# A change to a kernel

A Trainium2 kernel in raw Bass. Each change is traced through the code before it is run; then its result is given, and at the end why.

## The inputs

From the reference program:

~~~python
D_MODEL = 2048
BATCH = 1
SEQ = 256
DEPTH = 1
CTX_LEN = 256
GRID_W = 64
N_BRANCH = 4
BRANCH_W = D_MODEL // N_BRANCH
GROUP_W = 128
N_GROUPS = BRANCH_W // GROUP_W
N_IN_SLICES = 8
IN_W = N_IN_SLICES * BRANCH_W
POOL_WINDOWS = (2, 4, 8, 16)
CHUNK = 128
CONV_W = 4
LRU_C = 8.0
NA_HEADS = N_GROUPS
NA_HEAD_DIM = GROUP_W
NA_WIN_R = 8
NA_WIN_C = 16
D_FF = -(-(8 * D_MODEL) // (3 * 256)) * 256
EPS = 1e-6
NEG_INF = -1e30
kernel_name = "hybrid_pool_sgu_rglru_natten_gated_merge"
_drawn_inputs = setup_inputs
def setup_inputs(seed: int = 0) -> dict:
    key = jax.random.key(seed)
    ks = jax.random.split(key, 32)
    f32 = jnp.float32
    D = D_MODEL
    def nrm(k, shape, std):
        return jax.random.normal(k, shape, f32) * std
    a_c = jax.random.uniform(ks[21], (DEPTH, 2, BRANCH_W), f32, 0.9, 0.999)
    a_base = a_c ** (1.0 / LRU_C)
    return {
        "x": nrm(ks[0], (BATCH, SEQ, D), 1.0),
        "c": nrm(ks[1], (BATCH, D), 1.0),
        "ctx": nrm(ks[2], (BATCH, CTX_LEN, D), 1.0),
        "c_ctx": nrm(ks[3], (D,), 1.0),
        "w_mod": nrm(ks[4], (DEPTH, D, 6 * D), 0.5 * D ** -0.5),
        "b_mod": nrm(ks[5], (DEPTH, 6 * D), 0.02),
        "g_mix": 1.0 + nrm(ks[6], (DEPTH, D), 0.02),
        "g_ffn": 1.0 + nrm(ks[7], (DEPTH, D), 0.02),
        "g_final": 1.0 + nrm(ks[8], (D,), 0.02),
        "w_in": nrm(ks[9], (DEPTH, D, IN_W), D ** -0.5),
        "w_pool": nrm(ks[10], (DEPTH, N_GROUPS, GROUP_W, GROUP_W), GROUP_W ** -0.5),
        "pool_scale": 1.0 + nrm(ks[11], (DEPTH, BRANCH_W), 0.1),
        "gmlp_ln_g": 1.0 + nrm(ks[12], (DEPTH, BRANCH_W), 0.02),
        "w_sp": nrm(ks[13], (DEPTH, N_GROUPS, CHUNK, CHUNK), CHUNK ** -0.5),
        "b_sp": 1.0 + nrm(ks[14], (DEPTH, N_GROUPS, CHUNK), 0.1),
        "conv_w": nrm(ks[15], (DEPTH, CONV_W, BRANCH_W), CONV_W ** -0.5),
        "conv_b": nrm(ks[16], (DEPTH, BRANCH_W), 0.02),
        "w_rg": nrm(ks[17], (DEPTH, 2, N_GROUPS, GROUP_W, GROUP_W), GROUP_W ** -0.5),
        "b_rg": nrm(ks[18], (DEPTH, 2, BRANCH_W), 0.1),
        "w_ig": nrm(ks[19], (DEPTH, 2, N_GROUPS, GROUP_W, GROUP_W), GROUP_W ** -0.5),
        "b_ig": nrm(ks[20], (DEPTH, 2, BRANCH_W), 0.1),
        "lru_lam": jnp.log(a_base) - jnp.log1p(-a_base),
        "rpb": nrm(ks[22], (DEPTH, NA_HEADS, 2 * NA_WIN_R - 1, 2 * NA_WIN_C - 1), 0.1),
        "w_branch": nrm(ks[23], (DEPTH, N_BRANCH, BRANCH_W, D), BRANCH_W ** -0.5),
        "w_gate": nrm(ks[24], (DEPTH, D, N_BRANCH, D), D ** -0.5),
        "w_out": nrm(ks[25], (DEPTH, D, D), D ** -0.5),
        "w_ffn_gate": nrm(ks[26], (DEPTH, D, D_FF), D ** -0.5),
        "w_ffn_up": nrm(ks[27], (DEPTH, D, D_FF), D ** -0.5),
        "w_ffn_down": nrm(ks[28], (DEPTH, D_FF, D), D_FF ** -0.5),
    }
def setup_inputs(seed=0):
    import zlib
    import numpy as np
    out = dict(_drawn_inputs(seed))
    spreads = {}
    factors = {'g_mix': 5.79,
     'g_ffn': 33.597,
     'g_final': 23.021,
     'pool_scale': 14.576,
     'gmlp_ln_g': 67.16,
     'b_sp': 14.015,
     'b_rg': 23.971,
     'b_ig': 20.673,
     'rpb': 200.0,
     'conv_b': 10.387}
    for name, (base, spread) in spreads.items():
        noise = np.random.default_rng([zlib.crc32(name.encode()), seed]).standard_normal(out[name].shape)
        drawn = base * np.exp(spread * noise) if base else spread * noise
        out[name] = __import__('jax').numpy.asarray(drawn.astype(out[name].dtype))
    for name, factor in factors.items():
        out[name] = (out[name] * factor).astype(out[name].dtype)
    return out
~~~

## The kernel

This version passes the check below. Parts that the changes do not touch are left out, as marked.

~~~python
from contextlib import ExitStack
import numpy as np
import concourse.bass as bass
from concourse import mybir
F32 = mybir.dt.float32
F32R = mybir.dt.float32r
ALU = mybir.AluOpType
ACT = mybir.ActivationFunctionType
AX_X = mybir.AxisListType.X
P = 128
D = 2048
T = 256
KT = D // P
BW = 512
G4 = BW // P
NB = 4
DFF = 5632
FC = DFF // BW
RING = 4
PC = 2 * BW
GRID = 64
WIN_R, WIN_C = 8, 16
POOL_WINDOWS = (2, 4, 8, 16)
PAD = 8
ZW = T + 2 * PAD
CONV = 4
LW = T + CONV
EPS = 1e-6
MASKED = -1e30
NDR = 7
PITCH = 128
START = [("mod", 0, j) for j in range(16)]
for _q in range(3):
    for _j in range(16):
        if _j in (1, 5):
            START.append(("keys", _q, _j // 5))
        START.append(("mod", _q + 1, _j))
START += [("keys", 3, 0), ("keys", 3, 1)]
MOD_RING = 7
WIN0 = 0
MIX0 = WIN0 + 8 * 8
BLK = NB * 8 + NB * 2
OUT0 = MIX0 + 4 * BLK
FFN0 = OUT0 + 4 * 8
LOOP0 = FFN0 + 16
PRE0 = LOOP0 + (FC - 2) * 24
LAST0 = PRE0 + 24
ENDING = [(FC - 2, 0), (FC - 2, 1), (FC - 1, 0), (FC - 1, 1), (FC - 2, 2), (FC - 1, 2), (FC - 2, 3), (FC - 1, 3)]
S_POOL, S_U, S_V, S_LRU, S_LG, S_Q, S_K, S_VAL = range(8)
WIN_ORDER = (S_K, S_VAL, S_Q, S_LRU, S_POOL, S_V, S_U, S_LG)
PA_BMOD, PA_GMIX, PA_GFFN = 0, 96, 112
PB_PS, PB_CW, PB_CB, PB_BR, PB_BI, PB_LAM = 0, 4, 20, 24, 32, 40
PB_N = 48
CST_MASK, CST_N = 128, 192
ATT_A, ATT_B = 32, 49
POOL_AT = (58, 60, 62, 64)
SMALL_MM = 67
MOD2_0, EARLY, MOD_TILES = 24, 3, 3 * KT
MOD_AT = [[t for t in range(MOD_TILES) if 2 + t * (BLK - 2) // MOD_TILES == w] for w in range(BLK)]
LRU_AT = (71, 77, 83, 88)
class Own:
    def __init__(self, eng, sem):
        self.eng, self.sem, self.n, self.i, self.per = eng, sem, 0, None, 0
    def did(self, ins):
        ins.then_inc(self.sem, 1)
        self.n += 1
        return ins
    def wait(self, back=0):
        n = self.n - back
        self.eng.wait_ge(self.sem, n if self.i is None else n + self.i * self.per)
    def enter(self, i, first, per):
        self.i, self.per, self.n0 = i, per, self.n
        self.n -= first * per
    def leave(self, first, count):
        assert self.n + first * self.per - self.n0 == self.per, (self.n + first * self.per - self.n0, self.per)
        self.i = None
        self.n = self.n0 + count * self.per
def build(nc, x, c, ctx, c_ctx, w_mod, b_mod, g_mix, g_ffn, g_final, w_in, w_pool, pool_scale,
          gmlp_ln_g, w_sp, b_sp, conv_w, conv_b, w_rg, b_rg, w_ig, b_ig, lru_lam, rpb,
          w_branch, w_gate, w_out, w_ffn_gate, w_ffn_up, w_ffn_down, cst, rc, out):
    ctxs = ExitStack()
    with ctxs:
        def sb(name, shape, dt=F32):
            return ctxs.enter_context(nc.sbuf_tensor(name, shape, dt))
        def sem(name):
            return ctxs.enter_context(nc.semaphore(name))
        RAW = sb("RAW", [P, RING, PC])
        HI = sb("HI", [P, RING, PC], F32R)
        LO = sb("LO", [P, RING, PC], F32R)
        H = sb("H", [P, 2, KT, 2, T], F32R)
        HX = H[:, 1, :, :, :]
        Y = H[:, 0, :, :, :]
        HID = H[:, 0, 0:G4, :, :]
        HIDL = H[:, 0, G4:2 * G4, :, :]
        SCF = sb("SCF", [P, 2, KT])
        CST = sb("CST", [P, CST_N])
        IDENT = CST[:, 0:P]
        PA = sb("PA", [P, P])
        PB = sb("PB", [P, PB_N])
# ... lines 100 to 103 left out
        EPSC = sb("EPSC", [P, 1])
        ST = sb("ST", [P, 64])
        LRC = sb("LRC", [P, 8, 8])
        MR = sb("MR", [P, 2, BW])
        ACCM = sb("ACCM", [P, 2, BW])
        ATT = sb("ATT", [P, 8704])
        XT = ATT[:, 0:8192].rearrange("p (s k t) -> p s k t", s=2, k=KT)
        PAROW = ATT[:, 8192:8320]
        PBROW = ATT[0:PB_N, 8320:8448]
        RP = ATT[0:NB * NDR, 8448:8576]
        KTT = ATT[:, 0:2048].rearrange("p (h t) -> p h t", h=G4)
        VAL = ATT[:, 2048:4096].rearrange("p (s n) -> p s n", s=4)
        QT = ATT[:, 4096:5120].rearrange("p (h t) -> p h t", h=G4)
        TB = ATT[:, 5120:6656].rearrange("p (h j n) -> p h j n", h=G4, j=6)
        PT = ATT[:, 6656:8704].rearrange("p (h j t) -> p h j t", h=2, j=4)
        S4 = ATT[:, 0:4096].rearrange("p (n e) -> p n e", n=NB)
        MG = ATT[:, 4096:8192].rearrange("p (f e) -> p f e", f=4)
        LT = ATT[:, 4096:8192].rearrange("p (u a e) -> p u a e", u=2, a=4)
        ACC = ATT[:, 0:4096].rearrange("p (n e) -> p n e", n=4)
        SG = ATT[:, 4096:5120]
        TG = ATT[:, 5120:6144]
        HD = ATT[:, 6144:7168]
        BR = sb("BR", [P, 12896])
        XTOK = BR[:, 0:8192].rearrange("p (s n) -> p s n", s=4)
        MROW = BR[:, 8192:9216]
        RAWX = BR[:, 9216:12288].rearrange("p (s e) -> p s e", s=3)
        CROW = BR[0:2 * KT, 8192:8320]
        SCP = BR[:, 12288:12800].rearrange("p (k n) -> p k n", k=KT)
        PICK = BR[:, 12800:12802]
        LP = BR[:, 0:2080].rearrange("p (g s w) -> p g s w", g=G4, s=2)
        LG = BR[:, 2080:3104]
        RC = BR[:, 2080:3104].rearrange("p (g t) -> p g t", g=G4)
        U = BR[:, 3104:4128].rearrange("p (g t) -> p g t", g=G4)
        V = BR[:, 4128:5152].rearrange("p (s n) -> p s n", s=2)
        ZP = BR[:, 5152:6240].rearrange("p (g w) -> p g w", g=G4)
        Z = BR[:, 6240:7264].rearrange("p (b e) -> p b e", b=2)
        YF = BR[:, 7264:8288].rearrange("p (g t) -> p g t", g=G4)
        PR = BR[:, 6240:8288].rearrange("p (u e) -> p u e", u=4)
        SW = BR[:, 8288:11360].rearrange("p (m n) -> p m n", m=24)
        WSPT = BR[:, 11360:11872].rearrange("p (g n) -> p g n", g=G4)
        LNG = BR[:, 11872:12384]
        BSP = BR[:, 12384:12896]
        HS = BR[:, 11360:11616]
        XM = BR[:, 0:4096].rearrange("p (s n) -> p s n", s=2)
        XMT = BR[:, 4096:8192].rearrange("p (k t) -> p k t", k=KT)
        DIAG = BR[:, 4096:6144].rearrange("p (k n) -> p k n", k=KT)
        ACCG = BR[:, 4096:6144].rearrange("p (m n) -> p m n", m=4)
        MR4 = BR[:, 8192:10240].rearrange("p (s e) -> p s e", s=4)
        ACCB = BR[:, 10368:11904].rearrange("p (s e) -> p s e", s=3)
        JUNK = ATT[:, 8192:8704]
        TMP = ATT[:, 7168:8192].rearrange("p (s n) -> p s n", s=2)
        DG = ATT[:, 7168:7424].rearrange("p (s n) -> p s n", s=2)
        GROW = (MR[:, 0, :], MR[:, 1, :], ACCM[:, 0, :], ACCM[:, 1, :])
        GROWS = (MR.rearrange("p s e -> p (s e)"), ACCM.rearrange("p s e -> p (s e)"))
        GFB = BR[:, 10368:12416]
        ONES = BR[:, 10240:10240 + P]
        OTOK = ATT[:, 0:4096].rearrange("p (n s e) -> p n s e", n=4, s=2)
        ps = ctxs.enter_context(nc.psum_tensor("ps", [P, 8, BW], F32))
        def pair(b):
            return ps[:, b:b + 2, :]
        def mod_raw(p):
            slot = p % MOD_RING
            extra = (MR.rearrange("p s e -> p (s e)"), ACCM.rearrange("p s e -> p (s e)"), RAW[:, 2, :], RAW[:, 3, :])
            return RAWX[:, slot, :] if slot < 3 else extra[slot - 3]
        def flat(ap):
            return ap.rearrange("p (b e) -> p b e", b=2)
        toeplitz = nc.dram_tensor("toeplitz_rows", [NB * NDR * GRID * PITCH], F32, kind="Internal").ap()
        landed = [sem(f"piece_landed{s}") for s in range(RING)]
        mod1_landed = [sem(f"mod1_landed{s}") for s in range(MOD_RING)]
        keys_landed = [sem(f"keys_landed{s}") for s in range(2)]
        hi_done = sem("hi_done")
        lo_done = sem("lo_done")
        used = sem("piece_used")
        own_a, own_v = sem("act_own"), sem("dve_own")
        S = {}
        def s(name):
            if name not in S:
                S[name] = sem(name)
            return S[name]
        def view(w):
            return w.rearrange("(q t p) n -> p q t n", t=2, p=P)
        v_mod, v_in, v_out = view(w_mod[0]), view(w_in[0]), view(w_out[0])
        v_gate = w_gate[0].rearrange("(q t p) b n -> p q t (b n)", t=2, p=P)
        v_branch = w_branch[0].rearrange("b (q t p) n -> p (b q) t n", t=2, p=P)
        v_fg, v_fu, v_fd = view(w_ffn_gate[0]), view(w_ffn_up[0]), view(w_ffn_down[0])
        block = ctxs.enter_context(nc.Block())
        @block.sync
        def _(sp):
            def mod_piece(p, view, q, col):
                if p >= MOD_RING:
                    sp.wait_ge(s("mod1_used"), p - MOD_RING + 1)
                sp.dma_start(mod_raw(p).rearrange("p (t n) -> p t n", t=2),
                             view[:, q, :, col:col + BW]).then_inc(mod1_landed[p % MOD_RING], 16)
            def key_piece(p):
                if p >= 2:
                    sp.wait_ge(lo_done, p - 2 + 1 + 4)
                sp.dma_start(RAW[:, p % 2, :].rearrange("p (t n) -> p t n", t=2),
                             v_in[:, p, :, S_K * BW:(S_K + 1) * BW]).then_inc(keys_landed[p % 2], 16)
            def piece(p, j, view, q, col):
                sp.wait_ge(lo_done, p + 1)
                sp.dma_start(RAW[:, j % RING, :].rearrange("p (t n) -> p t n", t=2),
                             view[:, q, :, bass.ds(col, BW)]).then_inc(landed[j % RING], 16)
            sp.dma_start(CROW[0:KT, :], c[0].rearrange("(a n) -> a n", n=P)).then_inc(s("crow_in"), 16)
            sp.dma_start(CROW[KT:2 * KT, :], c_ctx.rearrange("(a n) -> a n", n=P)).then_inc(s("crow_in"), 16)
            sp.dma_start(CST[:, :], cst).then_inc(s("cst_in"), 16)
            tokens = (ctx[0, 0:P, :], ctx[0, P:T, :], x[0, 0:P, :], x[0, P:T, :])
            for k in range(4):
                sp.dma_start(XTOK[:, k, :], tokens[k]).then_inc(s(f"tokens{k}"), 16)
            for kind, q, j in START:
                if kind == "mod":
                    mod_piece(16 * q + j, v_mod, j % 8, (1 - j // 8) * D + q * BW)
                else:
                    key_piece(2 * q + j)
            sp.wait_ge(s("mod1_used"), 64)
            sp.wait_ge(lo_done, 8 + 4)
            for n, sl in enumerate(WIN_ORDER):
                if n == 0:
                    continue
                for j in range(8):
                    piece(WIN0 + 8 * n + j, j, v_in, j, sl * BW)
            def gates(f, base):
                with sp.Fori(0, NB) as n:
                    for j in range(8):
                        piece(base + n * 8 + j, j, v_gate, j, n * D + f * BW)
            def branches(f, base):
                for j in range(8):
                    piece(base + 32 + j, j, v_branch, j, f * BW)
            with sp.Fori(0, 4) as f:
                gates(f, MIX0 + f * BLK)
                branches(f, MIX0 + f * BLK)
            with sp.Fori(0, 4) as n:
                for j in range(8):
                    piece(OUT0 + n * 8 + j, j, v_out, j, n * BW)
            for j in range(8):
                piece(FFN0 + j, j, v_fg, j, 0)
            for j in range(8):
                piece(FFN0 + 8 + j, j, v_fu, j, 0)
            with sp.Fori(1, FC - 1) as m:
                base = LOOP0 - 24 + m * 24
                for j in range(8):
                    piece(base + j, j, v_fg, j, m * BW)
                for j in range(8):
                    sp.wait_ge(lo_done, base + 8 + j + 1)
                    sp.dma_start(RAW[:, j % RING, :].rearrange("p (t n) -> p t n", t=2),
                                 v_fd[:, bass.ds(m * 2 - 2 + j % 2, 1), :, j // 2 * BW:j // 2 * BW + BW])\
                        .then_inc(landed[j % RING], 16)
                for j in range(8):
                    piece(base + 16 + j, j, v_fu, j, m * BW)
            for j in range(8):
                piece(PRE0 + j, j, v_fg, j, (FC - 1) * BW)
            for j in range(8):
                piece(PRE0 + 8 + j, j, v_fu, j, (FC - 1) * BW)
            for i, (m, n) in enumerate(ENDING):
                for j in range(2):
                    piece(PRE0 + 16 + 2 * i + j, 2 * i + j, v_fd, 2 * m + j, n * BW)
            for half in range(2):
                for t in range(2):
                    sp.wait_ge(s(f"rows_done{t}"), half + 1)
                    cols = slice(half * D // 2, (half + 1) * D // 2)
                    sp.dma_start(out[0, t * P:(t + 1) * P, cols].rearrange("p (n e) -> p n e", n=2),
                                 OTOK[:, 2 * half:2 * half + 2, t, :]).then_inc(s(f"stored{t}"), 16)
            for t in range(2):
                sp.wait_ge(s(f"stored{t}"), 32)
        @block.gpsimd
        def _(pool):
            rows = [(PAROW, 0, b_mod[0].rearrange("(a n) -> a n", n=P)),
                    (PAROW, PA_GMIX, g_mix[0].rearrange("(a n) -> a n", n=P)),
                    (PAROW, PA_GFFN, g_ffn[0].rearrange("(a n) -> a n", n=P)),
                    (PBROW, PB_PS, pool_scale[0].rearrange("(a n) -> a n", n=P)),
                    (PBROW, PB_CW, conv_w[0].rearrange("k (a n) -> (k a) n", n=P)),
                    (PBROW, PB_CB, conv_b[0].rearrange("(a n) -> a n", n=P)),
                    (PBROW, PB_BR, b_rg[0].rearrange("k (a n) -> (k a) n", n=P)),
                    (PBROW, PB_BI, b_ig[0].rearrange("k (a n) -> (k a) n", n=P)),
                    (PBROW, PB_LAM, lru_lam[0].rearrange("k (a n) -> (k a) n", n=P)),
]
# ... lines 279 to 303 left out
            def mod_group(g, slots, ring, landed):
                for k in range(KT):
                    pool.wait_ge(s("mod_used"), g * KT + (k + 3 - ring))
                    pool.dma_start(slots[:, k % ring, :], w_mod[0, k * P:(k + 1) * P, bass.ds(2 * D + g * BW, BW)])\
                        .then_inc(s(f"{landed}{k % ring}"), 16)
# ... lines 309 to 312 left out
                mod_group(g, MR4, 4, "mod4_landed")
            for t in range(2):
                pool.dma_start(XM[:, t, :], x[0, t * P:(t + 1) * P, :]).then_inc(s("x_again"), 16)
            with pool.Fori(9, 16) as g:
                mod_group(g, MR4, 4, "mod4_landed")
            pool.wait_ge(s("mod_read"), 12)
            pool.dma_start(GFB, g_final.rearrange("(a n) -> a n", a=1).to_broadcast([P, D])).then_inc(s("gfb_in"), 16)
            pool.wait_ge(s("xm_new"), 4)
            for half in range(2):
                pool.dma_start(GROWS[half], b_mod[:, 5 * D + half * 2 * BW:5 * D + (half + 1) * 2 * BW].to_broadcast([P, 2 * BW]))\
                    .then_inc(s("bias_in"), 16)
        @block.scalar
        def _(act):
            own = Own(act, own_a)
            def key_high(p):
                act.wait_ge(keys_landed[p % 2], 16 * (p // 2 + 1))
                act.wait_ge(used, p + 1)
                act.activation(HI[:, p % RING, :], RAW[:, p % 2, :], ACT.Copy).then_inc(hi_done, 1)
            def high(base4, j):
                act.wait_ge(landed[j % RING], base4 * 16 + 16 * (j // 4 + 1 - 8 // RING))
                act.wait_ge(used, base4 * 4 + j + 1)
                act.activation(HI[:, j % RING, :], RAW[:, j % RING, :], ACT.Copy).then_inc(hi_done, 1)
            act.wait_ge(s("consts_set"), 1)
            act.wait_ge(s("c_turned"), 1)
            act.activation(ST[:, 16:48], ps[:, 6, 0:2 * KT], ACT.Sigmoid).then_inc(s("sigc"), 1)
            def input_context(q):
                act.wait_ge(s("mod1_read"), 2 * (q // 2) + 2)
                if q == 0:
                    act.wait_ge(s("xt_act"), 8)
                    act.wait_ge(s("xt_dve"), 8)
                for k in (2 * q, 2 * q + 1):
                    i = act.activation(XT[:, 0, k, :], XT[:, 0, k, :], ACT.Identity, scale=A1[:, k, 1:2], bias=MC1[:, k, 1:2])
                i.then_inc(s("hc_float"), 1)
            def input_high(q):
                act.wait_ge(s("hc_float"), q + 1)
                act.wait_ge(s("h_float"), q + 1)
                act.activation(H[:, :, 2 * q:2 * q + 2, 0, :], XT[:, :, 2 * q:2 * q + 2, :], ACT.Copy).then_inc(s("h_hi"), 1)
            for k in range(4):
                act.wait_ge(s(f"tokens{k}"), 16)
                act.activation(ATT[:, k * D:(k + 1) * D], XTOK[:, k, :], ACT.Square, accum_out=ST[:, k:k + 1])\
                    .then_inc(s("ssq"), 1)
            act.wait_ge(s("ssq"), 4)
            act.activation(ST[:, 4:8], ST[:, 0:4], ACT.Sqrt, bias=EPSC[:, 0:1], scale=1.0 / D).then_inc(s("rms"), 1)
            for b in range(0, 16, 2):
                act.wait_ge(s("x_turned"), b + 1)
                act.activation(XT[:, b // 8, b % 4 * 4:b % 4 * 4 + 4, b // 4 % 2 * P:b // 4 % 2 * P + P],
                               ps[:, b % 4, :].rearrange("p (k t) -> p k t", k=4), ACT.Copy).then_inc(s("xt_act"), 1)
            for q in range(4):
                for part in range(2):
                    act.wait_ge(s("mod1_used"), 16 * q + 8 * part + 8)
                    if q:
                        act.wait_ge(s("mod1_turned"), 2 * q - 1 + part)
                    act.activation(MROW[:, part * BW:(part + 1) * BW], ps[:, 4 + part, :], ACT.Copy).then_inc(s("mrow"), 1)
                for t in range(2):
                    input_context(2 * q + t)
                    input_high(2 * q + t)
                for t in range(2):
                    key_high(2 * q + t)
            def evac_win(n):
                act.wait_ge(used, WIN0 + 8 * n + 8 + 4)
                sl = WIN_ORDER[n]
                if sl in (S_K, S_VAL, S_Q) and n < 2:
                    act.wait_ge(s("h_lo"), 8)
                if sl == S_K:
                    i = act.activation(KTT, ps[:, 0:4, :], ACT.Copy)
                elif sl == S_VAL:
                    i = act.activation(VAL, ps[:, 4:8, :], ACT.Copy)
                elif sl == S_Q:
                    i = act.activation(flat(ATT[:, 4096:5120]), pair(0), ACT.Copy, scale=float(P) ** -0.5)
                elif sl == S_LRU:
                    for g in range(G4):
                        i = act.activation(LP[:, g, :, 2:2 + T], ps[:, 4 + g, :].rearrange("p (s t) -> p s t", s=2), ACT.Copy)
                elif sl == S_POOL:
                    for b in range(2):
                        i = act.activation(ZP[:, 2 * b:2 * b + 2, PAD:PAD + T],
                                           ps[:, b, :].rearrange("p (g t) -> p g t", g=2), ACT.Copy)
                elif sl == S_V:
                    i = act.activation(V, pair(2), ACT.Copy)
                elif sl == S_U:
                    i = act.activation(flat(BR[:, 3104:4128]), pair(0), ACT.Copy)
                else:
                    act.wait_ge(s("pooled"), 1)
                    i = act.activation(flat(LG), pair(2), ACT.Copy)
                i.then_inc(s("win_read"), 1)
            def gate(f, n, b):
                act.wait_ge(used, f * BLK + (MIX0 + 8 * n + 8 + 4))
                if not isinstance(f, int):
                    act.wait_ge(s("merge_add"), f * 4 + (n + 1 - 4))
                elif n == 0:
                    act.wait_ge(s("att_out"), 4)
                elif n == 3:
                    act.wait_ge(s("gelu_made"), 1)
                act.activation(flat(S4[:, n, :]), pair(b), ACT.Sigmoid).then_inc(s("gate_read"), 1)
            def straight(w):
                if w % 8 == 3 and 8 < w < 68:
                    evac_win(w // 8 - 1)
                if w == 18:
                    act.wait_ge(s("params"), 1)
                    own.did(act.activation(LRC[:, 0, :], PB[:, PB_LAM:PB_LAM + 8], ACT.Abs))
                    own.wait()
                    act.activation(LRC[:, 1, :], LRC[:, 0, :], ACT.Exp, scale=-1.0).then_inc(s("explam"), 1)
                if w == 22:
                    act.wait_ge(s("wsp_turned"), 1)
                    act.activation(flat(BR[:, 11360:11872])[:, :, :], ps[:, 2, :].rearrange("p (b e) -> p b e", b=2), ACT.Copy)\
                        .then_inc(s("wspt"), 1)
                if w == 55:
                    act.wait_ge(s("v_stats"), 1)
                    act.activation(ST[:, 32:34], ST[:, 28:32].rearrange("p (t e) -> p t e", e=2)[:, :, 1], ACT.Sqrt,
                                   bias=EPSC[:, 0:1]).then_inc(s("v_std"), 1)
                for half, w0 in enumerate((ATT_A, ATT_B)):
                    if w == w0 + 4:
# ... lines 424 to 487 left out
            def merged_high(f):
                act.wait_ge(s("merge_add"), 4 * f + 4)
                act.wait_ge(used, MIX0 + 3 * BLK + 32 + 4)
                act.activation(HX[:, 4 * f:4 * f + 4, 0, :], MG[:, f, :].rearrange("p (k t) -> p k t", k=4), ACT.Copy)\
                    .then_inc(s("mg_hi"), 1)
            def gate1_rows(half):
                act.wait_ge(s("gate1_spread"), 1)
                act.activation(GROWS[half], pair(4 + 2 * half).rearrange("p b e -> p (b e)"), ACT.Copy).then_inc(s("gate1_rows"), 1)
            def square(n):
                act.wait_ge(s("xm_new"), n + 1)
                for t in range(2):
                    if n or t:
                        act.wait_ge(s("sq"), 2 * n + t)
                    act.activation(JUNK, XM[:, t, n * BW:(n + 1) * BW], ACT.Square,
                                   accum_out=ST[:, 16 + 4 * t + n:17 + 4 * t + n]).then_inc(s("sq"), 1)
            def x_columns(n):
                act.wait_ge(s("xm_turned"), n + 1)
                act.activation(XMT[:, 4 * n:4 * n + 4, :].rearrange("p k t -> p (k t)"),
                               pair(4 + 2 * (n % 2)).rearrange("p b e -> p (b e)"), ACT.Copy).then_inc(s("xmt_set"), 1)
            merged_high(0)
            for n in range(4):
                for j in range(8):
# ... lines 510 to 513 left out
                    if w in (7, 8):
                        gate1_rows(w - 7)
                    if n and j == 6:
                        square(n - 1)
                    if n and j == 7:
                        x_columns(n - 1)
            high(FFN0 // 4, 0)
# ... lines 521 to 535 left out
            def ffn_gate(m, last):
                act.wait_ge(used, last + 1 + 4)
                if isinstance(m, int) and m == 0:
                    act.wait_ge(s("h2_lo"), 8)
                else:
                    act.wait_ge(s("ffn_gate_read"), m)
                act.activation(flat(SG), pair(0), ACT.Sigmoid).then_inc(s("ffn_sig"), 1)
            def hidden_high(m, hid=HID):
                act.wait_ge(s("hid_turned"), m + 1)
                act.activation(hid[:, :, 0, :], pair(2).rearrange("p b (k t) -> p (b k) t", k=2), ACT.Copy).then_inc(s("hid_hi"), 1)
# ... lines 546 to 580 left out
        def _(dve):
            own = Own(dve, own_v)
            tt, ts, stt = dve.tensor_tensor, dve.tensor_scalar, dve.scalar_tensor_tensor
            def key_low(p):
                dve.wait_ge(hi_done, p + 1)
                tt(LO[:, p % RING, :], RAW[:, p % 2, :], HI[:, p % RING, :], ALU.subtract).then_inc(lo_done, 1)
            def low(p, j):
                dve.wait_ge(hi_done, p + 1)
                tt(LO[:, j % RING, :], RAW[:, j % RING, :], HI[:, j % RING, :], ALU.subtract).then_inc(lo_done, 1)
            dve.memset(EPSC[:, :], EPS).then_inc(lo_done, 1)
            dve.memset(ST[:, 57:58], 0.0).then_inc(lo_done, 1)
            dve.memset(ST[:, 55:56], 0.0).then_inc(s("mod_used"), 1)
            dve.memset(ST[:, 56:57], 0.0).then_inc(s("mod_used"), 1)
            dve.memset(ST[:, 48:49], 0.0).then_inc(lo_done, 1)
            dve.memset(ST[:, 49:50], 0.0).then_inc(lo_done, 1)
            dve.memset(RP, 0.0).then_inc(s("rp_zero"), 1)
            own.did(dve.memset(SCP, 0.0)); own.wait()
            dve.wait_ge(s("cst_in"), 16)
            own.did(dve.reduce_sum(PICK, IDENT.rearrange("p (g j) -> p j g", g=4)[:, 0:2, :], AX_X)); own.wait()
            dve.wait_ge(lo_done, 4)
            dve.memset(ST[:, 50:51], 0.0).then_inc(s("consts_set"), 1)
            dve.wait_ge(s("sigc"), 1)
            tt(SCF[:, :, :], ps[:, 6, 0:2 * KT].rearrange("p (w k) -> p w k", w=2),
               ST[:, 16:48].rearrange("p (w k) -> p w k", w=2), ALU.mult).then_inc(s("siluc"), 1)
            dve.wait_ge(s("siluc"), 1)
            dve.tensor_copy(SCP[:, :, 0:2], SCF[:, :, :].rearrange("p w k -> p k w")).then_inc(s("sc_set"), 1)
            def mod1_columns(q, part):
                dve.wait_ge(s("mod1_turned"), 2 * q + part + 1)
                rows = ps[:, 7, 64 + 16 * q + 8 * part:72 + 16 * q + 8 * part].rearrange("p (k w) -> p k w", w=2)
                k0 = (1 - part) * KT + 4 * q
                bias = PA[:, PA_BMOD + k0:PA_BMOD + k0 + 4]
                tt(MC1[:, k0:k0 + 4, :], rows, bias.unsqueeze(2).to_broadcast([P, 4, 2]), ALU.add).then_inc(s("mod1_read"), 1)
                dve.wait_ge(s("mod1_read"), 2 * q + part + 1)
                if part == 0:
                    own.did(stt(A1[:, 4 * q:4 * q + 4, :], MC1[:, k0:k0 + 4, :], 1.0,
                                PA[:, PA_GMIX + 4 * q:PA_GMIX + 4 * q + 4].unsqueeze(2).to_broadcast([P, 4, 2]), ALU.add, ALU.mult))
                    own.wait()
            def input_float(q):
                if q == 0:
                    dve.wait_ge(s("xt_act"), 8)
                    dve.wait_ge(s("xt_dve"), 8)
                for k in (2 * q, 2 * q + 1):
                    i = ts(XT[:, 1, k, :], XT[:, 1, k, :], A1[:, k, 0:1], MC1[:, k, 0:1], ALU.mult, ALU.add)
                i.then_inc(s("h_float"), 1)
            def input_low(q):
                dve.wait_ge(s("h_hi"), q + 1)
                tt(H[:, :, 2 * q:2 * q + 2, 1, :], XT[:, :, 2 * q:2 * q + 2, :], H[:, :, 2 * q:2 * q + 2, 0, :],
                   ALU.subtract).then_inc(s("h_lo"), 1)
            dve.wait_ge(s("rms"), 1)
            own.did(dve.reciprocal(ST[:, 4:8], ST[:, 4:8])); own.wait()
            for k in range(4):
                ts(XTOK[:, k, :], XTOK[:, k, :], ST[:, 4 + k:5 + k], None, ALU.mult).then_inc(s("rows_scaled"), 1)
            for b in range(1, 16, 2):
                dve.wait_ge(s("x_turned"), b + 1)
                dve.tensor_copy(XT[:, b // 8, b % 4 * 4:b % 4 * 4 + 4, b // 4 % 2 * P:b // 4 % 2 * P + P],
                                ps[:, b % 4, :].rearrange("p (k t) -> p k t", k=4)).then_inc(s("xt_dve"), 1)
            dve.wait_ge(s("params_turned"), 1)
            own.did(dve.tensor_copy(PA[:, :], ps[:, 6, 0:P]))
            own.did(dve.tensor_copy(PB[:, :], ps[:, 7, 0:PB_N]))
            own.wait()
            dve.memset(ST[:, 51:52], 0.0).then_inc(s("params"), 1)
            for q in range(4):
                for part in range(2):
                    mod1_columns(q, part)
                for t in range(2):
                    input_float(2 * q + t)
                for t in range(2):
                    input_low(2 * q + t)
                for t in range(2):
                    key_low(2 * q + t)
            dve.memset(ST[:, 52:53], 0.0).then_inc(s("h_free"), 1)
            own.did(dve.memset(LP[:, :, :, 0:2], 0.0))
            own.did(dve.memset(LP[:, :, :, 2 + T:LW], 0.0))
            own.did(dve.memset(ZP[:, :, 0:PAD], 0.0))
            own.did(dve.memset(ZP[:, :, PAD + T:ZW], 0.0))
            def split_low(hi_sem, n, lo, src, hi_ap, done):
                dve.wait_ge(s(hi_sem), n)
                tt(lo, src, hi_ap, ALU.subtract).then_inc(s(done), 1)
            def mod_tile(g, k, acc):
                if isinstance(g, int) and g < EARLY:
                    src = MR[:, k % 2, :]
                    dve.wait_ge(s(f"mod_landed{k % 2}"), g * (KT // 2 * 16) + 16 * (k // 2 + 1))
                else:
                    src = MR4[:, k % 4, :]
                    dve.wait_ge(s(f"mod4_landed{k % 4}"), g * (KT // 4 * 16) + 16 * (k // 4 + 1 - EARLY * KT // 4))
                if k:
                    dve.wait_ge(s("mod_used"), g * KT + (k + 2))
                    i = stt(acc, src, SCF[:, 0, k:k + 1], acc, ALU.mult, ALU.add)
                else:
                    i = ts(acc, src, SCF[:, 0, k:k + 1], None, ALU.mult)
                i.then_inc(s("mod_used"), 1)
            def mod_columns(g, bank):
                dve.wait_ge(s("mod_turned"), g + 1)
                sums = MC2[:, bass.ds(g * 4, 4)]
                own.did(dve.reduce_sum(sums, ps[:, bank, :].rearrange("p (k n) -> p k n", k=4), AX_X))
                own.wait()
                tt(sums, sums, PA[:, bass.ds(g * 4 + 32, 4)], ALU.add).then_inc(s("mod_read"), 1)
            def straight(w):
                if MOD2_0 <= w < MOD2_0 + EARLY * KT:
                    mod_tile((w - MOD2_0) // 16, (w - MOD2_0) % 16, ACCM[:, (w - MOD2_0) // 16 % 2, :])
                if w in (47, 63):
                    mod_columns((w - 47) // 16, 0)
                if w == 20:
                    dve.wait_ge(s("explam"), 1)
                    own.did(ts(LRC[:, 2, :], LRC[:, 1, :], 2.0, None, ALU.add)); own.wait()
                    own.did(dve.reciprocal(LRC[:, 2, :], LRC[:, 2, :])); own.wait()
                    own.did(tt(LRC[:, 2, :], LRC[:, 2, :], LRC[:, 1, :], ALU.mult)); own.wait()
                    own.did(tt(LRC[:, 3, :], LRC[:, 2, :], LRC[:, 2, :], ALU.mult)); own.wait()
                    own.did(ts(LRC[:, 4, :], LRC[:, 3, :], 1.0 / 17, 1.0 / 15, ALU.mult, ALU.add)); own.wait()
                    for d in (13, 11, 9, 7, 5, 3, 1):
                        own.did(tt(LRC[:, 4, :], LRC[:, 4, :], LRC[:, 3, :], ALU.mult)); own.wait()
                        own.did(ts(LRC[:, 4, :], LRC[:, 4, :], 1.0 / d, None, ALU.add)); own.wait()
                    own.did(stt(LRC[:, 4, :], LRC[:, 4, :], 2.0, LRC[:, 2, :], ALU.mult, ALU.mult)); own.wait()
                    own.did(ts(LRC[:, 5, :], PB[:, PB_LAM:PB_LAM + 8], -1.0, 0.0, ALU.mult, ALU.max)); own.wait()
                    own.did(tt(LRC[:, 5, :], LRC[:, 5, :], LRC[:, 4, :], ALU.add)); own.wait()
                    own.did(ts(LRC[:, 6, :], LRC[:, 5, :], 4.0, None, ALU.mult))
                    own.did(ts(LRC[:, 7, :], LRC[:, 5, :], -8.0, None, ALU.mult))
                if w == 26:
                    dve.wait_ge(s("tb_in"), 16 * 8)
                    tt(TB.rearrange("p h j n -> p (h j) n"), TB.rearrange("p h j n -> p (h j) n"),
                       CST[:, CST_MASK:CST_MASK + GRID].unsqueeze(1).to_broadcast([P, 24, GRID]), ALU.add).then_inc(s("tb"), 1)
                for half, w0 in enumerate((ATT_A, ATT_B)):
                    if w == w0 + 4:
# ... lines 704 to 778 left out
                for g in range(G4):
                    if w == LRU_AT[g] + 6:
                        z = Z[:, g % 2, :]
                        for d in range(2):
                            n = 2 * g + d
                            R, I, TH, EA = (LT[:, d, k, :] for k in range(4))
# ... lines 785 to 789 left out
                    if w == LRU_AT[g] + 8:
                        for d in range(2):
                            n = 2 * g + d
                            R, I, TH, EA = (LT[:, d, k, :] for k in range(4))
# ... lines 794 to 865 left out
            def merged_low(f):
                split_low("mg_hi", f + 1, HX[:, 4 * f:4 * f + 4, 1, :], MG[:, f, :].rearrange("p (k t) -> p k t", k=4),
                          HX[:, 4 * f:4 * f + 4, 0, :], "mg_lo")
            def a2():
                dve.wait_ge(s("mod_read"), 12)
                stt(A2[:, :], MC2[:, 2 * KT:3 * KT], 1.0, PA[:, PA_GFFN:PA_GFFN + KT], ALU.add, ALU.mult).then_inc(s("a2"), 1)
            def gate1_spread():
                dve.wait_ge(s("mod_read"), 4)
                tt(DIAG, IDENT.unsqueeze(1).to_broadcast([P, KT, P]), MC2[:, 0:KT].unsqueeze(2).to_broadcast([P, KT, P]),
                   ALU.mult).then_inc(s("gate1_diag"), 1)
            def residual(n):
                if n == 0:
                    dve.wait_ge(s("gate1_rows"), 2)
                    dve.wait_ge(s("x_again"), 32)
                dve.wait_ge(used, OUT0 + 8 * n + 8 + 4)
                own.did(tt(TMP, pair(2 * (n % 2)), GROW[n].unsqueeze(1).to_broadcast([P, 2, BW]), ALU.mult)); own.wait()
                xm = XM[:, :, n * BW:(n + 1) * BW]
                tt(xm, xm, TMP, ALU.add).then_inc(s("xm_new"), 1)
            merge(3, 2, 0)
            merged_low(0)
            for n in range(4):
                for j in range(8):
                    low(OUT0 + 8 * n + j, j)
                    if n == 0 and j < 3:
                        if j == 0:
                            merge(3, 3, 2)
# ... lines 892 to 894 left out
                    if 8 * n + j == 17:
                        mod_columns(11, 6)
                    if n and j == 3:
                        residual(n - 1)
                    if n == 2 and j >= 4:
                        dve.memset(ACC[:, j - 4, :], 0.0).then_inc(s("down_read"), 1)
            a2()
# ... lines 902 to 915 left out
            RSTD = ps[:, 4, 0:T]
            def h2_low(q):
                split_low("h2_hi", q + 1, HX[:, 2 * q:2 * q + 2, 1, :], flat(MG[:, q // 2, q % 2 * 512:q % 2 * 512 + 512]),
                          HX[:, 2 * q:2 * q + 2, 0, :], "h2_lo")
# ... lines 920 to 929 left out
            def ffn_gated(m):
                dve.wait_ge(s("ffn_sig"), m + 1)
                tt(flat(TG), pair(0), flat(SG), ALU.mult).then_inc(s("ffn_gate_read"), 1)
            def hidden(m, last):
                dve.wait_ge(used, last + 1 + 4)
                dve.wait_ge(s("ffn_gate_read"), m + 1)
                tt(flat(HD), pair(2), flat(TG), ALU.mult).then_inc(s("hid_float"), 1)
            def hidden_low(m, hid=HID):
                dve.wait_ge(s("hid_hi"), m + 1)
                tt(hid[:, :, 1, :], pair(2).rearrange("p b (k t) -> p (b k) t", k=2), hid[:, :, 0, :], ALU.subtract)\
                    .then_inc(s("hid_lo"), 1)
            def down(m, n, last):
                dve.wait_ge(used, last + 1 + 4)
                dve.wait_ge(s("down_read"), m * 4 + (n + 1))
                tt(flat(ACC[:, n, :]), pair(4 + 2 * (n % 2)), flat(ACC[:, n, :]), ALU.add).then_inc(s("down_read"), 1)
            for w in range(9, 16):
                low(FFN0 + w, w)
                if w == 12:
                    ffn_gated(0)
            def chunk(m, mod):
                base = LOOP0 - 24 + m * 24
                for w in range(24):
                    low(base + w, w)
                    if mod and w >= 8:
                        mod_tile(m + 11, w - 8, ACCG[:, bass.ds(m - 1, 1), :].rearrange("p o n -> p (o n)"))
                    if w == 3:
# ... lines 956 to 967 left out
            def gate2_rows(half):
                dve.wait_ge(s("bias_in"), 32)
                dve.wait_ge(s("gate2_spread"), half + 1)
                own.did(tt(GROWS[half], pair(4 + 2 * half).rearrange("p b e -> p (b e)"), GROWS[half], ALU.add))
                own.wait()
                dve.memset(ST[:, 60 + half:61 + half], 0.0).then_inc(s("gate2_rows"), 1)
            def final_add(n):
                acc = ACC[:, n, :].rearrange("p (s e) -> p s e", s=2)
                xm = XM[:, :, n * BW:(n + 1) * BW]
                own.did(tt(acc, acc, GROW[n].unsqueeze(1).to_broadcast([P, 2, BW]), ALU.mult)); own.wait()
                own.did(tt(xm, xm, acc, ALU.add)); own.wait()
            def final_down(n):
                dve.wait_ge(used, PRE0 + 16 + 2 * ENDING.index((FC - 1, n)) + 2 + 4)
                xm = XM[:, :, n * BW:(n + 1) * BW]
                own.did(tt(TMP, pair(4 + 2 * (n % 2)), GROW[n].unsqueeze(1).to_broadcast([P, 2, BW]), ALU.mult)); own.wait()
                tt(xm, xm, TMP, ALU.add).then_inc(s("xf_new"), 1)
                dve.wait_ge(s("xf_new"), n + 1)
                tt(OTOK[:, n, :, :], xm, GFB[:, n * BW:(n + 1) * BW].unsqueeze(1).to_broadcast([P, 2, BW]), ALU.mult)\
                    .then_inc(s("y_new"), 1)
# ... lines 987 to 1024 left out
        def _(pe):
            mm = pe.matmul
            def turn(o, src, start=True):
                n = src.shape[0]
                return mm(o, src, IDENT[0:n, 0:n], start=start, stop=True, is_transpose=True, skip_group_check=True)
            def rows3(o, wh, wl, xh, xl, first, last):
                mm(o, wh, xh, start=first, stop=False, skip_group_check=True)
                mm(o, wh, xl, start=False, stop=False, skip_group_check=True)
                return mm(o, wl, xh, start=False, stop=last, skip_group_check=True)
            def ready(p):
                pe.wait_ge(lo_done, p + 1 + 4)
            def weights(j, t, f):
                a = slice(t * BW + f * P, t * BW + f * P + P)
                return HI[:, j % RING, a], LO[:, j % RING, a]
            def piece(p, j, moving, outs, k0, first, last):
                ready(p)
                for t in range(2):
                    xh, xl = moving(k0 + t)
                    for f in range(4):
                        o, opens = outs(f)
                        i = rows3(o, *weights(j, t, f), xh, xl, first and t == 0 and opens, last and t == 1)
                i.then_inc(used, 1)
            def piece_rows(p, j, lhs, outs, k0, first, last):
                ready(p)
                for t in range(2):
                    wh, wl = HI[:, j % RING, t * BW:(t + 1) * BW], LO[:, j % RING, t * BW:(t + 1) * BW]
                    for q, o in enumerate(outs):
                        xh, xl = lhs(k0 + t, q)
                        mm(o, xh, wh, start=first and t == 0, stop=False, skip_group_check=True)
                        mm(o, xh, wl, start=False, stop=False, skip_group_check=True)
                        i = mm(o, xl, wh, start=False, stop=last and t == 1, skip_group_check=True)
                i.then_inc(used, 1)
            def halves(b):
                return lambda f: (ps[:, b + f // 2, f % 2 * T:f % 2 * T + T], f % 2 == 0)
            def banks(b):
                return lambda f: (ps[:, b + f, :], True)
            def both(k):
                return H[:, :, k, 0, :], H[:, :, k, 1, :]
            def only_x(k):
                return HX[:, k, 0, :], HX[:, k, 1, :]
            def turned_tokens(k, q):
                a = slice(q % 2 * P, q % 2 * P + P)
                return H[:, q // 2, k, 0, a], H[:, q // 2, k, 1, a]
# ... lines 1068 to 1072 left out
            def params_turn():
                pe.wait_ge(s("rows_in"), 16 * 9)
                pe.wait_ge(s("siluc"), 1)
                turn(ps[:, 6, 0:P], PAROW)
                turn(ps[:, 7, 0:PB_N], PBROW).then_inc(s("params_turned"), 1)
            def rows_turn(b):
                pe.wait_ge(s("rows_scaled"), b // 4 + 1)
                if b >= 4:
                    pe.wait_ge(s("xt_dve" if b % 2 else "xt_act"), b // 2 - 1)
                for k in range(4):
                    kk = b % 4 * 4 + k
                    m = turn(ps[:, b % 4, k * P:k * P + P], XTOK[:, b // 4, kk * P:kk * P + P], start=k == 0)
                m.then_inc(s("x_turned"), 1)
            def mod_pair(q, i):
                part, p = i // 4, 16 * q + 2 * i
                for p1 in (p, p + 1):
                    pe.wait_ge(mod1_landed[p1 % MOD_RING], 16 * (p1 // MOD_RING + 1))
                if q and i % 4 == 0:
                    pe.wait_ge(s("mrow"), 2 * q - 1 + part)
                for g in range(4):
                    k = 4 * (i % 4) + g
                    m = mm(ps[32 * g:32 * g + 32, 4 + part, :], SCP[:, k, :], mod_raw(p + g // 2)[:, g % 2 * BW:(g % 2 + 1) * BW],
                           start=i % 4 == 0, stop=i % 4 == 3, skip_group_check=True, tile_position=(0, 32 * g))
                m.then_inc(s("mod1_used"), 2)
            def mod1_turn(q, part):
                pe.wait_ge(s("mrow"), 2 * q + part + 1)
                pe.wait_ge(s("params"), 1)
                if q + part:
                    pe.wait_ge(s("mod1_read"), 2 * q + part)
                for k in range(4):
                    c = 64 + 16 * q + 8 * part + 2 * k
                    m = mm(ps[:, 7, c:c + 2], MROW[:, part * BW + k * P:part * BW + (k + 1) * P], PICK,
                           start=True, stop=True, skip_group_check=True)
                m.then_inc(s("mod1_turned"), 1)
            def keys(q):
                for j in range(2):
                    p, k0 = 2 * q + j, 4 * q + 2 * j
                    pe.wait_ge(s("h_lo"), p + 1)
                    ready(p)
                    for t in range(2):
                        for f in range(4):
                            i = rows3(ps[:, f, :], *weights(p, t, f), *both(k0 + t), p + t == 0, p == 7 and t == 1)
                            if t == 1 and f == 3:
                                i.then_inc(used, 1)
                            yield
# ... lines 1118 to 1127 left out
            for q in range(1, 4):
                work = keys(q - 1)
                for i in range(8):
                    mod_pair(q, i)
# ... lines 1132 to 1138 left out
            mod1_turn(3, 1)
            for _ in keys(3):
                pass
            def mod_turn(g, acc, bank):
                pe.wait_ge(s("mod_used"), g * KT + (KT + 2))
                for k in range(4):
                    i = turn(ps[:, bank, k * P:(k + 1) * P], acc[:, k * P:(k + 1) * P], start=k == 0)
                i.then_inc(s("mod_turned"), 1)
# ... lines 1147 to 1211 left out
            for n, sl in enumerate(WIN_ORDER):
# ... lines 1213 to 1220 left out
                for j in range(8):
# ... lines 1222 to 1231 left out
                    straight(8 * n + j)
                    if sl == S_LRU and j == 7:
                        mm(ps[:, 3, 0:2], IDENT, CST[:, 0:2], start=True, stop=True, skip_group_check=True).then_inc(s("h_last_read"), 1)
            def gate_group(base, n):
                for j in range(8):
                    piece(base + 8 * n + j, j, only_x, halves(2 * (n % 2)), 2 * j, j == 0, j == 7)
                    yield 8 * n + j
            def branch_group(base, n):
                for j in range(2):
                    piece(base + 32 + 2 * n + j, 2 * n + j, lambda k: (Y[:, k, 0, :], Y[:, k, 1, :]), halves(2 * (n % 2)),
                          4 * n + 2 * j, j == 0, j == 1)
# ... lines 1243 to 1276 left out
            def tokens_of(src):
                return lambda k, q: (src[:, k, 0, q * P:q * P + P], src[:, k, 1, q * P:q * P + P])
            def row_banks(b):
                return [ps[:, b, :], ps[:, b + 1, :]]
            def gate1_spread():
                pe.wait_ge(s("gate1_diag"), 1)
                pe.wait_ge(s("mod_read"), 11)
                for n in range(4):
                    i = mm(ps[:, 4 + n, :], ONES, DIAG[:, 4 * n:4 * n + 4, :], start=True, stop=True)
                i.then_inc(s("gate1_spread"), 1)
# ... lines 1287 to 1299 left out
            for n in range(4):
# ... lines 1301 to 1304 left out
                for j in range(8):
                    if n == 0 and j % 2 == 0:
                        pe.wait_ge(s("mg_lo"), j // 2 + 1)
                    piece_rows(OUT0 + 8 * n + j, j, tokens_of(HX), row_banks(2 * (n % 2)), 2 * j, j == 0, j == 7)
                    if 8 * n + j == 4:
                        gate1_spread()
                    if 8 * n + j == 12:
                        pe.wait_ge(s("gate1_rows"), 2)
                        mod_turn(11, ACCB[:, 2, :], 6)
                    if n and j == 3:
                        xm_turn(n - 1)
            xm_turn(3)
# ... lines 1317 to 1325 left out
            def down_group(p, i, n, hid=HID, first=True, last=True):
                for j in range(2):
                    piece_rows(p + j, 2 * i + j, tokens_of(hid), row_banks(4 + 2 * (n % 2)), 2 * j, first and j == 0, last and j == 1)
            def hidden_turn(m):
                pe.wait_ge(s("hid_float"), m + 1)
                for k in range(4):
                    for t in range(2):
                        i = turn(ps[:, 2 + k // 2, k % 2 * T + t * P:k % 2 * T + t * P + P],
                                 HD[:, t * BW + k * P:t * BW + (k + 1) * P], start=k % 2 + t == 0)
                i.then_inc(s("hid_turned"), 1)
            def gate_pieces(m, base):
                pe.wait_ge(s("ffn_gate_read"), m)
                for j in range(8):
                    piece_rows(base + j, j, tokens_of(HX), row_banks(0), 2 * j, j == 0, j == 7)
                    if j == 1:
                        hidden_turn(m - 1)
            def up_pieces(m, base):
                pe.wait_ge(s("hid_lo"), m)
                for j in range(8):
                    piece_rows(base + j, j, tokens_of(HX), row_banks(2), 2 * j, j == 0, j == 7)
# ... lines 1346 to 1361 left out
            for i, (m, n) in enumerate(ENDING):
                if m == FC - 2 and n < 2:
                    pe.wait_ge(s("gate2_rows"), n + 1)
                elif m == FC - 2:
# ... lines 1366 to 1371 left out
_INS = ['x', 'c', 'ctx', 'c_ctx', 'w_mod', 'b_mod', 'g_mix', 'g_ffn', 'g_final', 'w_in', 'w_pool', 'pool_scale',
        'gmlp_ln_g', 'w_sp', 'b_sp', 'conv_w', 'conv_b', 'w_rg', 'b_rg', 'w_ig', 'b_ig', 'lru_lam', 'rpb',
        'w_branch', 'w_gate', 'w_out', 'w_ffn_gate', 'w_ffn_up', 'w_ffn_down']
def shape_constants():
    cst = np.zeros((P, CST_N), np.float32)
    cst[:, 0:P] = np.eye(P)
    col = np.arange(GRID)
    start = np.clip(col - WIN_C // 2, 0, GRID - WIN_C)
    ok = (col[None, :] >= start[:, None]) & (col[None, :] < start[:, None] + WIN_C)
    cst[:, CST_MASK:CST_MASK + GRID] = np.tile(np.where(ok, 0.0, MASKED), (2, 1))
    t = np.arange(T)
    rc = [1.0 / (np.clip(t + w // 2, 0, T) - np.clip(t - w // 2, 0, T)) for w in POOL_WINDOWS]
    return cst, np.concatenate(rc).astype(np.float32)
def kernel(**inputs):
# ... lines 1386 to 1390 left out
    for name, a in [(n, inputs[n]) for n in _INS] + [("cst", cst), ("rc", rc)]:
        a = np.ascontiguousarray(a)
        arrays[f"in_{name}"] = a
        args.append(nc.dram_tensor(f"in_{name}", a.shape, mybir.dt.from_np(a.dtype), kind="ExternalInput").ap())
    args.append(nc.dram_tensor("out_0", (1, T, D), F32, kind="ExternalOutput").ap())
# ... lines 1396 to 1399 left out
~~~

## The check

Each version is built for the chip and then run in the instruction-level simulator with its race detector on. The run must end, and the outputs must be finite and agree with the reference within bounds. A version can fail by a data race, a semaphore race, a deadlock, NaN or inf, wrong values, a read of memory that it has not written, or a refusal by the build. The simulator fills memory that was never written with NaN and refuses most reads of bytes that still belong to an earlier tile.

## Change 1, to the kernel above

~~~diff
--- before.py
+++ after.py
@@ -29,13 +29,12 @@
 MASKED = -1e30
 NDR = 7
 PITCH = 128
-START = [("mod", 0, j) for j in range(16)]
-for _q in range(3):
+START = []
+for _q in range(4):
     for _j in range(16):
-        if _j in (1, 5):
-            START.append(("keys", _q, _j // 5))
-        START.append(("mod", _q + 1, _j))
-START += [("keys", 3, 0), ("keys", 3, 1)]
+        if _j in (9, 13):
+            START.append(("keys", _q, _j // 13))
+        START.append(("mod", _q, _j))
 MOD_RING = 7
 WIN0 = 0
 MIX0 = WIN0 + 8 * 8
@@ -214,12 +213,14 @@
                     mod_piece(16 * q + j, v_mod, j % 8, (1 - j // 8) * D + q * BW)
                 else:
                     key_piece(2 * q + j)
-            sp.wait_ge(s("mod1_used"), 64)
-            sp.wait_ge(lo_done, 8 + 4)
             for n, sl in enumerate(WIN_ORDER):
                 if n == 0:
                     continue
                 for j in range(8):
+                    if n == 1 and j == 0:
+                        sp.wait_ge(lo_done, 8 + 4)
+                    if n == 1 and j in (2, 3):
+                        sp.wait_ge(s("mod1_used"), 64)
                     piece(WIN0 + 8 * n + j, j, v_in, j, sl * BW)
             def gates(f, base):
                 with sp.Fori(0, NB) as n:
@@ -363,11 +364,12 @@
                     if q:
                         act.wait_ge(s("mod1_turned"), 2 * q - 1 + part)
                     act.activation(MROW[:, part * BW:(part + 1) * BW], ps[:, 4 + part, :], ACT.Copy).then_inc(s("mrow"), 1)
+                    if part == 0:
+                        for t in range(2):
+                            key_high(2 * q + t)
                 for t in range(2):
                     input_context(2 * q + t)
                     input_high(2 * q + t)
-                for t in range(2):
-                    key_high(2 * q + t)
             def evac_win(n):
                 act.wait_ge(used, WIN0 + 8 * n + 8 + 4)
                 sl = WIN_ORDER[n]
@@ -642,12 +644,13 @@
             for q in range(4):
                 for part in range(2):
                     mod1_columns(q, part)
+                    if part == 0:
+                        for t in range(2):
+                            key_low(2 * q + t)
                 for t in range(2):
                     input_float(2 * q + t)
                 for t in range(2):
                     input_low(2 * q + t)
-                for t in range(2):
-                    key_low(2 * q + t)
             dve.memset(ST[:, 52:53], 0.0).then_inc(s("h_free"), 1)
             own.did(dve.memset(LP[:, :, :, 0:2], 0.0))
             own.did(dve.memset(LP[:, :, :, 2 + T:LW], 0.0))
~~~

### Trace

1. Inventory of the diff.
   - START: each group q now sends mods 0 to 8, `("keys", q, 0)`, mods 9 to 12, `("keys", q, 1)`, mods 13 to 15. It touches the order of the sync queue, RAW slots 0 and 1, and the mod ring.
   - Sync: the two waits before the `WIN_ORDER` loop move inside it. `lo_done` 12 now comes before piece 8, and `mod1_used` 64 before pieces 10 and 11.
   - Scalar: `key_high(2q)` and `key_high(2q+1)` move from the end of group q to after its `part == 0` MROW copy. They touch HI, `hi_done`, `used`.
   - Vector: `key_low(2q)` and `key_low(2q+1)` move to after `mod1_columns(q, 0)`. They touch LO and `lo_done`.

2. START counts. `_j in (9, 13)` with `_j // 13` gives 0 at 9 and 1 at 13. Pieces are `2 * q + j`: 0,1, then 2,3, 4,5, 6,7. Mods are 0 to 63 in order. There are 64 mods and 8 keys, each sent once, so nothing is missing or doubled.

3. RAW slots of the keys. Is RAW slot p%2 overwritten while it is still read? `sp.wait_ge(lo_done, p - 2 + 1 + 4)` needs p+3. The four opening memsets give 4 and `key_low(p)` brings `lo_done` to p+5, so `key_low(p-2)` gives exactly p+3. That instruction waited for `hi_done` p-1, hence for the Scalar read of the same slot. Piece 2 waits for 5, piece 4 for 7, piece 7 for 10. Both readers are covered.
   `keys_landed[p % 2]` has one DMA in flight per semaphore, because piece p+2 is issued only after piece p was consumed. The Scalar waits are 16, 16, 32, 32, and so on to 64. A full count therefore means that all data landed, as "DMA: Bandwidth & Descriptors" in the Trainium skill requires of one semaphore per slot.

4. HI and LO slots. `act.wait_ge(used, p + 1)`: `evac_win` waits for `used` 8n+8+4, so the count carries an offset of 4 and p+1 means that piece p-4 is finished. For p = 0 to 3 the offset suffices. For p = 4, 5 the wait needs `keys(0)`, which the Tensor engine runs in its loop q=1. For p = 6, 7 it needs `keys(1)`, loop q=2. Scalar reaches `key_high(4)` only after the q=2 MROW copy, which itself needs `mod1_used` 40, a loop q=2 event. The slot is protected by the wait wherever the call stands. `key_low(p)` follows `hi_done` p+1, and so inherits that protection for LO.
   `hi_done` and `lo_done` keep the same order of increments, 0 to 7, each from one engine. No wait can be met by another piece's increment.

5. Question: does Scalar, now blocked in `key_high(2q+1)` before the part 1 MROW copy, close a cycle? Piece 2q+1 leaves sync after mod 16q+12, which waits for `mod1_used` 16q+6: pairs 0 to 2 of group q. Those pairs need at most `mrow` 2q-1 (at i=0), the copy of (q-1, 0), already issued by Scalar in the previous group. Pair i=4 needs `mrow` 2q, the copy of (q-1, 1), also from the previous group. Trip q=0: key 0 needs `mod1_used` 2, key 1 needs 6, and no `mrow` wait applies. Trip q=3: key 7 needs `mod1_used` 54 and `lo_done` 10. No cycle through Scalar.

6. Question: does sync, blocked at piece 2q before mod 16q+9, starve the mods that its release needs? It waits for `key_low(2q-2)`, which now stands after `mod1_columns(q-1, 0)` and so needs `mod1_turn(q-1, 0)`. That turn needs `mrow` 2q-1 and `mod1_read` 2q-2. The copy needs `mod1_used` 16(q-1)+8. All these mods precede the blocked piece. Pairs 0 to 3 of group q have mods 16q to 16q+7 issued as well, so for this wait the turn may stand up to pair 3 of group q. Trip q=1: key 2 waits for `lo_done` 5, from `key_low(0)`, after turn (0,0), using mods 0 to 7. Mod 8 of group 1, p=24, waits for `mod1_used` 18, pair (1,0), whose operands were issued.
   The position of the part 0 turn lies in the left-out lines 1118 to 1138. A turn of (q-1, 0) after pair (q, 4) would deadlock. `mod1_turn(3, 1)` stands directly after the loop; it comes after (3,0) by its `mrow` and `mod1_read` counts, which fits turns placed in or right at the end of their own group.

7. Vector order. Sequence now: columns (q,0), lows, columns (q,1), floats, input lows. `key_low(2q+1)` blocks columns (q,1) until `hi_done` 2q+2. Scalar supplies this before its part 1 copy, with no dependence on columns (q,1) or `h_float`. The interleaved `keys(q-1)` needs `h_lo` up to 2q. `input_low` of group q-1 depends on `h_hi`, reached by Scalar after the part 1 copy and `mod1_read` 2q; all come from group q-1. This closes.

8. The moved sync waits. Piece 8 writes RAW slot 0, last held by key 6; piece 9 writes slot 1, last held by key 7. `lo_done` 12 is the count after `key_low(7)`, and it stands before j=0, so both slots are free. Pieces 10 and 11 write RAW slots 2 and 3. `mod_raw` puts ring slots 5 and 6 there; their last mods are 61 (61%7=5) and 62 (62%7=6). `mod1_used` 64 is the count after the last pair and is waited for before j=2. Pieces 8 and 9 touch no mod ring storage: RAWX, MR, ACCM and RAW 2, 3 hold it. Piece 12 onward follows in the same queue.
   `landed[0]` for piece 8 is waited for at 32+16(1-2)=16, its first increment, which is unchanged.

9. What did a late `lo_done` 12 imply that an early one no longer does? It used to come after `input_low(7)`. The PSUM write of S_VAL goes to banks 4 to 7, while `mod1_columns(3, 1)` reads bank 7 on Vector. The Tensor queue first runs `keys(3)`, with `pe.wait_ge(s("h_lo"), p + 1)` reaching 8. `h_lo` 8 follows `h_float` 8, after `mod1_read` 8, so the bank 7 read is finished. Bank 5's last copy is covered by `mrow` 8 in `mod1_turn(3, 1)`. Banks 0 to 3 as transpose output were emptied before `input_float(0)`, hence before `h_lo` 1. `evac_win` writes ATT only after its own wait `h_lo` 8. All stand without `lo_done`.

10. `h_free`. Its memset formerly stood behind `key_low(7)`, hence behind `hi_done` 8 and Scalar's `input_high(7)`. Now it stands behind `input_low(7)`, which waits for `h_hi` 8, the same Scalar work. `columns(3, 1)` with `mod1_turned` 8 covers MROW and PICK readers, and `mrow` 8 before it covers RAWX. The readers of `h_free` and the Pool waits at 279 to 303 are left out, so they are not judged. The memsets of LP and ZP overlay XTOK, whose last Tensor reads were waited for through `x_turned`.

11. Weighing. No new operand or buffer appears, and only order changes. The riskiest new access is the DMA of pieces 8 and 9 into RAW 0 and 1 while mods may still be live. It is closed by `sp.wait_ge(lo_done, 8 + 4)` together with the separate placement of RAW 2 and 3 behind `mod1_used` 64. The remaining doubts are a deadlock from an unseen turn position, and an unseen wait that leaned on the late `lo_done`. The forecast is a pass.

Verdict before the run: it passes the check (chance of passing: 84 in 100).

### Result

The version passed the check. It also gave the right result on a Trainium2 chip.

## Why change 1 passed

A near version failed with a data race:

~~~text
RaceCondition: Single-core race (core 0)
WRITE(RAW) without proper synchronization with prior op READ(RAW) which is Activation instruction #46, but this WRITE is only synchronized with Activation instructions through #41. The current op is SDMA packets on HWDGE queue of SP (qSPDynamicHW) engines 0,1,2,3,4,5,6,7,8,9,10,11,12,13,14,15 (#79 on engine 0).
Prior Instruction I-1382 : ACT Activation wait:S[piece_used]>=7 out=[dt.float32r@HI_set+2048:[[4096, 128], [1, 1024]]] in=[dt.float32@RAW_set:[[4096, 128], [1, 1024]], 0, 1, 0] func=ActivationFunctionType.Copy  update:S[hi_done]++1
[cut]
~~~

From that version to this one:

~~~diff
--- before.py
+++ after.py
@@ -218,4 +218,6 @@
                     continue
                 for j in range(8):
+                    if n == 1 and j == 0:
+                        sp.wait_ge(lo_done, 8 + 4)
                     if n == 1 and j in (2, 3):
                         sp.wait_ge(s("mod1_used"), 64)
~~~

The easiest place to break is sync's piece 8, which reuses RAW slot 0 after key 6. `sp.wait_ge(lo_done, p + 1)` asks for 9, the same value key 6 asked for itself (6 - 2 + 1 + 4), so it adds nothing. `lo_done` is 4 after the opening memsets and p + 5 after `key_low(p)`, so 9 means only that key 4 is consumed. Piece 9 asks for 10, as key 7 did. What holds is `sp.wait_ge(lo_done, 8 + 4)`: 12 comes after `key_low(7)`, which follows both reads of slots 0 and 1.

The near version lacks only that line. Its message names an SP-queue DMA writing RAW and a Scalar Copy with `piece_used>=7`, HI+2048 and RAW offset 0. These match `key_high(6)`: used 6 + 1, HI slot 2, RAW slot 0. The writer is not named and is likely piece 8. The Scalar order is synchronised only through #41, likely `input_high(4)`: by the printed code it lies five Activation instructions before `key_high(6)`, the named #46. It is likely reached through mod 63's wait on `mod1_used` and the Tensor queue's interleaved `keys(2)`. The `mod1_used` 64 wait stands in both versions but only from j = 2, too late for piece 8. The rule comes from the code's counts and the message.

The trace in hindsight. The forecast was right. Step 8 decided it: `lo_done` 12 before piece 8, `mod1_used` 64 before piece 10. It did not notice that piece 8's own wait equals key 6's.

Step 9 is false in "`evac_win` writes ATT only after its own wait `h_lo` 8": S_Q is n = 2 and writes ATT 4096:5120, but the wait needs `n < 2`. It is covered by the same wait at n = 0 and 1, earlier on the Scalar queue.

The other counts recompute correctly. Step 6 rested on the left-out place of the part 0 turn and step 10 on left-out readers of `h_free`; the pass settles both for the simulator, and the chip run gave the right result.

To carry over. When a wait before a reused DMA slot is moved or dropped, compare each piece's remaining threshold, offsets included, with the count after the slot's last reader. Be suspicious where it equals the threshold that admitted the slot's previous occupant.
